# A change to a kernel

A Trainium2 kernel in Tile. Each change is traced through the code before it is run; then its result is given, and at the end why.

## The inputs

From the reference program:

~~~python
D_MODEL = 1024
BATCH = 1
SEQ = 256
DEPTH = 2
HEAD_DIM = 64
N_Q_HEADS = 8
N_KV_HEADS = 2
GQA_GROUP = N_Q_HEADS // N_KV_HEADS
ATTN_WIDTH = N_Q_HEADS * HEAD_DIM
KV_WIDTH = N_KV_HEADS * HEAD_DIM
N_CONV_GROUPS = 8
CONV_WIDTH = N_CONV_GROUPS * HEAD_DIM
MIX_WIDTH = ATTN_WIDTH + CONV_WIDTH
CONV_K = 3
WINDOW = 128
BLOCK = 128
D_FF = 2816
NORM_EPS = 1e-6
Q_END = ATTN_WIDTH
K_END = Q_END + KV_WIDTH
V_END = K_END + KV_WIDTH
CB_END = V_END + CONV_WIDTH
CC_END = CB_END + CONV_WIDTH
CH_END = CC_END + CONV_WIDTH
IN_WIDTH = CH_END
DEPTH_2 = 1
N_META = 16
GRID_W = 64
EPS = 1e-6
MLA_HEADS = 8
MLA_NOPE = 128
MLA_ROPE = 64
MLA_V = 128
MLA_Q_RANK = 256
MLA_KV_RANK = 256
MLA_WIDTH = MLA_HEADS * MLA_V
ROPE_BASE = 10000.0
Q_BLOCK = 128
NA_HEADS = 16
NA_HEAD_DIM = 64
NA_WIDTH = NA_HEADS * NA_HEAD_DIM
NA_WIN_R = 8
NA_WIN_C = 16
D_INNER = MLA_WIDTH + NA_WIDTH
IN_SIZES = (MLA_Q_RANK, MLA_KV_RANK, MLA_ROPE, MLA_WIDTH, NA_WIDTH, NA_WIDTH, NA_WIDTH, NA_WIDTH)
def setup_inputs(seed=0):
    out = dict(first_inputs(seed))
    for name, value in second_inputs(seed + 1).items():
        if name != "x":
            out[name + "_2"] = value
    return out
def setup_inputs(seed=0):
    import zlib
    import numpy as np
    out = dict(_drawn_inputs(seed))
    spreads = {}
    factors = {'attn_sink': 4.513,
     'norm_w_2': 6.012,
     'q_lat_norm_w_2': 8.0,
     'kv_lat_norm_w_2': 8.0,
     'mla_qn_w_2': 8.0,
     'mla_qpe_w_2': 8.0,
     'mla_kn_w_2': 8.0,
     'mla_kpe_w_2': 8.0,
     'na_q_norm_w_2': 8.0,
     'na_k_norm_w_2': 8.0,
     'na_meta_bias_2': 3.65}
    for name, (base, spread) in spreads.items():
        noise = np.random.default_rng([zlib.crc32(name.encode()), seed]).standard_normal(out[name].shape)
        drawn = base * np.exp(spread * noise) if base else spread * noise
        out[name] = jnp.asarray(drawn.astype(out[name].dtype))
    for name, factor in factors.items():
        out[name] = (out[name] * factor).astype(out[name].dtype)
    return out
~~~

## The kernel

This version passes the check below. Parts that the changes do not touch are left out, as marked.

~~~python
import math
from contextlib import ExitStack
import numpy as np
import concourse.bass as bass
import concourse.bacc as bacc
import concourse.tile as tile
from concourse import mybir
from concourse.bass_utils import run_bass_kernel_spmd
from concourse.masks import make_identity
F32 = mybir.dt.float32
F32R = mybir.dt.float32r
U32 = mybir.dt.uint32
AF = mybir.ActivationFunctionType
ALU = mybir.AluOpType
AX = mybir.AxisListType
PSUM = bass.MemoryType.PSUM
DRAM = bass.MemoryType.DRAM
ENG = mybir.EngineType
P = 128
D = 1024
T = 256
NM = 16
TK = T + NM
KT = D // P
DFF = 2816
NG = DFF // 256
NF = DFF // P
DEPTH = 2
NH = 8
EPS = 1e-6
BIG = 1.0e30
NAH = 16
DRN = 7
WARM = 28
G_F1, G_MX, G_F2 = 0, 16, 32
G_FIN, G_N2, G_CONV, G_LAT, G_HEAD = 48, 56, 64, 88, 92
G_ALL = 102
class Weave:
    def __init__(self, most=6):
        self.active, self.queue, self.most = [], [], most
    def add(self, gens):
        self.queue += gens
    def tick(self, start=1):
        for g in list(self.active):
            if next(g, self) is self:
                self.active.remove(g)
        while start and self.queue and len(self.active) < self.most:
            g = self.queue.pop(0)
            next(g)
            self.active.append(g)
            start -= 1
    def drain(self):
        while self.active or self.queue:
            self.tick()
class Kernel:
    def __init__(self, nc, tc, ctx, a):
        self.nc, self.tc, self.ctx, self.a = nc, tc, ctx, a
        pool = lambda name, **kw: ctx.enter_context(tc.tile_pool(name=name, **kw))
        self.cp = pool("cp", bufs=1)
        self.ring = pool("ring", bufs=1)
        self.xp = pool("xp", bufs=1)
        self.wp = pool("wp", bufs=1)
        self.sp = pool("sp", bufs=1)
        self.ps = pool("ps", bufs=1, space=PSUM)
        self.dp = pool("dp", bufs=1, space=DRAM)
        self.n = 0
        self.todo = []
    def nm(self, s):
        self.n += 1
        return f"{s}_{self.n}"
    def chunk(self, dt=F32, w=TK):
        return self.wp.tile([P, w], dt, tag="c", name=self.nm("c"), bufs=51)
    def small(self, w, tag="sm", p=P, bufs=24):
        return self.sp.tile([p, w], F32, tag=tag, name=self.nm(tag), bufs=bufs)
    def pp(self, dt=F32R):
        return self.wp.tile([P, 512], dt, tag="pp", name=self.nm("pp"), bufs=14)
    def ptile(self):
        return self.wp.tile([P, 384], F32, tag="p", name=self.nm("p"), bufs=6)
    def bank(self):
        return self.ps.tile([P, 512], F32, tag="ps", name=self.nm("ps"), bufs=8)
    def unit(self, src, pieces=1):
        nc = self.nc
        raw = self.ring.tile([P, 1024], F32, tag="wr", name=self.nm("wr"), bufs=5)
        h = self.ring.tile([P, 1024], F32R, tag="wh", name=self.nm("wh"), bufs=6)
        l = self.ring.tile([P, 1024], F32R, tag="wl", name=self.nm("wl"), bufs=6)
        n = 1024 // pieces
        for i in range(pieces):
            nc.sync.dma_start(out=raw[:, i * n:(i + 1) * n], in_=src[:, i * n:(i + 1) * n])
        for i in range(pieces):
            self.split(raw[:, i * n:(i + 1) * n], h[:, i * n:(i + 1) * n], l[:, i * n:(i + 1) * n])
        return h, l
    def mm3(self, out, a, b, start, stop, skip=False):
        mm = self.nc.tensor.matmul
        kw = dict(skip_group_check=True) if skip else {}
        mm(out, lhsT=a[0], rhs=b[0], start=start, stop=False, **kw)
        mm(out, lhsT=a[0], rhs=b[1], start=False, stop=False, **kw)
        mm(out, lhsT=a[1], rhs=b[0], start=False, stop=stop, **kw)
    def split(self, src, h, l):
        self.nc.scalar.copy(h, src)
        self.nc.vector.tensor_tensor(out=l, in0=src, in1=h.bitcast(F32), op=ALU.subtract)
    def consts(self):
        nc, cp, a = self.nc, self.cp, self.a
        t = lambda w, name, p=P, dt=F32: cp.tile([p, w] if isinstance(w, int) else [p] + w, dt, name=name)
        self.ident = t(P, "ident")
        make_identity(nc, self.ident)
        self.ones = t(P, "ones")
        nc.vector.memset(self.ones, 1.0)
        self.mhalf = t(4, "mhalf")
        nc.vector.memset(self.mhalf, -0.5)
        nc.scalar.copy(t(4, "act0"), self.mhalf)
        self.gains = t(G_ALL, "gains")
        nc.sync.dma_start(out=self.gains, in_=a["gains"])
    def warm(self, n):
        ps = self.bank()
        for _ in range(n):
            self.nc.tensor.transpose(ps[:, :P], self.ones, self.ident)
    def xT_load(self, q):
        nc = self.nc
        r = self.pp(F32)
        nc.sync.dma_start(out=r, in_=self.a["xT"][q])
        for i in range(2):
            k = 2 * q + i
            g = self.gains[:, G_F1 + k:G_F1 + k + 1]
            src = r[:, i * T:(i + 1) * T]
            nc.scalar.mul(self.xh[k][:, :T], src, g)
            nc.vector.scalar_tensor_tensor(out=self.xl[k][:, :T], in0=src, scalar=g, in1=self.xh[k][:, :T].bitcast(F32),
                                           op0=ALU.mult, op1=ALU.subtract)
    def load_x(self):
        nc = self.nc
        self.x = self.xp.tile([P, 2, D], F32, name="x")
        for t in range(2):
            nc.sync.dma_start(out=self.x[:, t, :], in_=self.a["x"][t])
        self.inv0 = [self.inv_tok(self.x[:, t, :], D) for t in range(2)]
    def late_consts(self):
        nc, cp, a = self.nc, self.cp, self.a
        t = lambda w, name, p=P, dt=F32: cp.tile([p, w] if isinstance(w, int) else [p] + w, dt, name=name)
        self.dist = t(384, "dist")
        nc.sync.dma_start(out=self.dist, in_=a["dist"])
        self.sink = t(DEPTH * NH, "sink")
        nc.sync.dma_start(out=self.sink, in_=a["sink"].partition_broadcast(P))
        self.sink8 = t(DEPTH * NH, "sink8")
        nc.vector.tensor_scalar(out=self.sink8, in0=self.sink, scalar1=8.0, scalar2=None, op0=ALU.mult)
        self.g2 = t(8, "g2")
        nc.vector.tensor_tensor(out=self.g2, in0=self.gains[:, G_FIN:G_FIN + 8], in1=self.gains[:, G_N2:G_N2 + 8], op=ALU.mult)
    def inv_tok(self, src, n, p=P):
        nc = self.nc
        s = self.small(2)
        for i in range(2):
            scr = self.pp(F32)
            nc.scalar.activation(scr[:p], src[:, i * 512:(i + 1) * 512], AF.Square, accum_out=s[:p, i:i + 1])
        nc.vector.tensor_tensor(out=s[:p, 0:1], in0=s[:p, 0:1], in1=s[:p, 1:2], op=ALU.add)
        return self.rs_tok(s[:, 0:1], n, p)
    def rs_tok(self, s, n, p=P):
        nc = self.nc
        m = self.small(1)
        nc.vector.tensor_scalar(out=m[:p], in0=s[:p], scalar1=1.0 / n, scalar2=EPS, op0=ALU.mult, op1=ALU.add)
        inv = self.small(1)
        nc.gpsimd.tensor_tensor(out=inv[:p], in0=m[:p], in1=self.mhalf[:p, :1], op=ALU.pow)
        return inv
    def new_xT(self):
        self.xh = [self.xp.tile([P, TK], F32R, tag=f"xh{k}", name=self.nm("xh")) for k in range(KT)]
        self.xl = [self.xp.tile([P, TK], F32R, tag=f"xl{k}", name=self.nm("xl")) for k in range(KT)]
    def xT_part(self, t, half, gain):
        nc = self.nc
        pss = [self.bank() for _ in range(2)]
        ks = [4 * half + i for i in range(4)]
        at = lambda i: pss[i // 2][:, (i % 2) * P:(i % 2 + 1) * P]
        cs = slice(t * P, (t + 1) * P)
        for i, k in enumerate(ks):
            nc.tensor.transpose(at(i), self.x[:, t, k * P:(k + 1) * P], self.ident)
        for i, k in enumerate(ks):
            nc.scalar.mul(self.xh[k][:, cs], at(i), gain[:, k:k + 1])
        for i, k in enumerate(ks):
            nc.vector.scalar_tensor_tensor(out=self.xl[k][:, cs], in0=at(i), scalar=gain[:, k:k + 1],
                                           in1=self.xh[k][:, cs].bitcast(F32), op0=ALU.mult, op1=ALU.subtract)
    def contract(self, items, finish, tail=4, mid=None):
        acc = {(t, half): self.bank() for half in range(2) for t in range(2)}
        n = len(items)
        got = {}
        def step(i, t, half):
            lh, w = got[i]
            self.mm3(acc[t, half], (lh[0][t], lh[1][t]),
                     (w[0][:, half * 512:half * 512 + 512], w[1][:, half * 512:half * 512 + 512]), i == 0, i == n - 1)
        for i in range(n - tail):
            got[i] = items[i]()
# ... lines 186 to 201 left out
        for half in range(2):
# ... lines 203 to 210 left out
    def flush(self, age=0):
        while self.todo and self.todo[0][0] + 1 >= age:
            self.todo.pop(0)[1]()
        for e in self.todo:
            e[0] += 1
    def residual(self, scale, gain, last=False):
        nc = self.nc
        def finish(t, half, acc):
            xs = self.x[:, t, half * 512:half * 512 + 512]
            if scale == 1.0:
# ... lines 221 to 223 left out
            if last:
                nc.sync.dma_start(out=self.a["out"][t, :, half * 512:half * 512 + 512], in_=xs)
                return
            if (t, half) == (0, 0):
                self.new_xT()
                self.inv = [None, None]
            self.todo.append([0, lambda: after(t, half)])
        def after(t, half):
            self.xT_part(t, half, gain)
            if half == 1:
                self.inv[t] = self.inv_tok(self.x[:, t, :], D)
        return finish
    def ffn(self, gu, wd, gain_next, extra=iter(()), first=False):
# ... lines 237 to 239 left out
        def act(j, banks):
            hs[j] = []
            inv = self.inv0
            for t in range(2):
                s = self.chunk()[:, :256]
                nc.scalar.activation(s, banks[t][:, :256], AF.Silu, scale=inv[t])
                h = self.chunk()[:, :256]
                nc.vector.scalar_tensor_tensor(out=h, in0=banks[t][:, 256:], scalar=inv[t], in1=s, op0=ALU.mult, op1=ALU.mult)
                hs[j].append(h)
        def mid(j):
            tb = self.bank()
            for t in range(2):
                for c in range(2):
                    nc.tensor.transpose(tb[:, c * 256 + t * P:c * 256 + (t + 1) * P], hs[j][t][:, c * P:(c + 1) * P], self.ident)
            hts[j] = self.pp(), self.pp()
            self.split(tb, *hts[j])
        def item(f):
            def get():
                w = self.unit(wd[f])
                o = (f % 2) * 256
                return tuple([x[:, o + t * P:o + (t + 1) * P] for t in range(2)] for x in hts[f // 2]), w
            return get
        down = None
        for j in range(NG):
            banks = [self.bank() for _ in range(2)]
            for q in range(4):
                if first and j == 0:
                    self.xT_load(q)
                u = self.unit(gu[j, q], 2 if first and j == 0 and q < 2 else 1)
                if first and j == 0 and q == 3:
                    self.load_x()
                for t in range(2):
                    for k in (2 * q, 2 * q + 1):
                        o = (k % 2) * 512
                        self.mm3(banks[t], (xh[k][:, t * P:(t + 1) * P], xl[k][:, t * P:(t + 1) * P]),
                                 (u[0][:, o:o + 512], u[1][:, o:o + 512]), k == 0, k == KT - 1)
                if j == 0 and q == 0 and not first:
                    self.flush()
                    self.inv0 = self.inv
                late = first and j == 1
                if late and q == 0:
                    act(0, prev)
                if q == (2 if late else 0) and j > 0:
                    mid(j - 1)
                for _ in range(2 * (q == 3) if late else (q in (1, 2) and 0 < j < NG - 1)):
                    if down is None:
                        down = self.contract([item(f) for f in range(NF)], self.residual(0.5, gain_next), mid=lambda: mid(NG - 1))
                    next(down)
            if first and j == 0:
                prev = banks
            else:
                act(j, banks)
            if j > 1:
                next(extra, None)
                next(extra, None)
        for _ in down:
            pass
    def bcast_inv(self, invs, width):
        nc = self.nc
        ps = self.bank()
        o = 0
        for inv, n in invs:
            dg = self.wp.tile([P, P], F32, tag="dg", name=self.nm("dg"), bufs=2)
            nc.vector.tensor_scalar(out=dg[:n, :n], in0=self.ident[:n, :n], scalar1=inv[:n], scalar2=None, op0=ALU.mult)
            nc.tensor.matmul(ps[:, o:o + n], lhsT=self.ones[:n, :], rhs=dg[:n, :n], start=True, stop=True)
            o += n
        return ps
    def proj_part(self, pr, ks):
        w, ps, n = pr
        for k in ks:
            self.mm3(ps[:, :n], (w[0][:, k * P:(k + 1) * P], w[1][:, k * P:(k + 1) * P]),
                     (self.xh[k][:, :n], self.xl[k][:, :n]), k == 0, k == KT - 1)
        return ps
    def proj(self, src, n):
        return self.proj_part((self.unit(src), self.bank(), n), range(KT))
    def proj_first(self, srcs):
        prs = [(self.unit(src), self.bank(), n) for src, n in srcs]
        for i, pr in enumerate(prs):
            self.proj_part(pr, range(4))
            if i == 1:
                self.flush()
        return [self.proj_part(pr, range(4, KT)) for pr in prs]
    def mixer(self, l, w_in, w_out, gain_next):
        nc = self.nc
        ib, ib2 = self.chunk()[:, :T], self.chunk()[:, :T]
        def scaled_split(ps):
            r = self.chunk()[:, :T]
            nc.vector.tensor_tensor(out=r, in0=ps[:, :T], in1=ib, op=ALU.mult)
            h, lo = self.chunk(F32R)[:, :T], self.chunk(F32R)[:, :T]
            self.split(r, h, lo)
            return h, lo
        cat, q, kv, wv = {}, {}, {}, Weave()
        def values(ps):
            vT = self.chunk()[:, :T]
            nc.vector.tensor_tensor(out=vT, in0=ps[:, :T], in1=ib, op=ALU.mult)
            kv["vT"] = vT
        def values2():
            pv = self.bank()
            for b in range(2):
                nc.tensor.transpose(pv[:, b * P:(b + 1) * P], kv["vT"][:, b * P:(b + 1) * P], self.ident)
            kv["v"] = self.chunk(F32R)[:, :T], self.chunk(F32R)[:, :T]
            self.split(pv[:, :T], *kv["v"])
# ... lines 342 to 407 left out
        def item(c):
            def get():
                w = self.unit(w_out[c])
                h, lo = cat[c]
                return ([h[:, t * P:(t + 1) * P] for t in range(2)], [lo[:, t * P:(t + 1) * P] for t in range(2)]), w
            return get
        p_k, p_q, p_v, p_q1 = self.proj_first([(w_in[c], T) for c in (0, 2, 1, 3)])
        inv = self.inv
        ps = self.bcast_inv([(inv[0], P), (inv[1], P)], T)
# ... lines 417 to 421 left out
        nc.scalar.activation(ib2, ps[:, :T], AF.Square)
        wv.add([soft(0, 0), soft(0, 1), soft(1, 0), soft(1, 1)])
        for c in (2, 3):
            q[c] = scaled_split(self.proj(w_in[2 + c], T))
            wv.add([soft(c, 0), soft(c, 1)])
            wv.tick()
        values2()
        for c in range(4):
            for _ in conv(c):
                wv.tick()
        out = self.contract([item(c) for c in (4, 5, 6, 7, 0, 1, 2, 3)], self.residual(1.0, gain_next))
        for _ in range(4):
            next(out)
            wv.tick()
        wv.drain()
        for _ in out:
            pass
    def rsqrt(self, m, p=P, w=TK):
        nc = self.nc
        y = self.chunk()[:p, :w]
        nc.scalar.activation(y, m, AF.Ln)
        nc.scalar.activation(y, y, AF.Exp, scale=-0.5)
        t = self.chunk()[:p, :w]
        nc.vector.tensor_tensor(out=t, in0=y, in1=y, op=ALU.mult)
        nc.vector.scalar_tensor_tensor(out=t, in0=t, scalar=-0.5, in1=m, op0=ALU.mult, op1=ALU.mult)
        nc.vector.scalar_tensor_tensor(out=y, in0=t, scalar=1.5, in1=y, op0=ALU.add, op1=ALU.mult)
        return y
    def block2_early(self):
        nc, cp, a, sp = self.nc, self.cp, self.a, self.sp
        t = lambda w, name, p=P, dt=F32: cp.tile([p, w] if isinstance(w, int) else [p] + w, dt, name=name)
        self.metaT = t([KT, NM], "metaT")
        nc.sync.dma_start(out=self.metaT, in_=a["metaT"])
        meta = [self.pp(F32) for _ in range(2)]
        s = t(2, "ms")
        for i in range(2):
            nc.sync.dma_start(out=meta[i][:NM], in_=a["meta"][:, i * 512:(i + 1) * 512])
            scr = self.pp(F32)
            nc.scalar.activation(scr[:NM], meta[i][:NM], AF.Square, accum_out=s[:NM, i:i + 1])
        nc.vector.tensor_tensor(out=s[:NM, 0:1], in0=s[:NM, 0:1], in1=s[:NM, 1:2], op=ALU.add)
        m = t(1, "mm")
        nc.vector.tensor_scalar(out=m[:NM], in0=s[:NM, 0:1], scalar1=1.0 / D, scalar2=EPS, op0=ALU.mult, op1=ALU.add)
        self.inv_meta = t(1, "minv")
        nc.gpsimd.tensor_tensor(out=self.inv_meta[:NM], in0=m[:NM], in1=self.mhalf[:NM, :1], op=ALU.pow)
        self.mbias = t(NAH * NM, "mbias")
        nc.sync.dma_start(out=self.mbias, in_=a["meta_bias"].partition_broadcast(P))
    def block2_tables(self):
        self.block2_early()
        yield
        yield from self.block2_consts()
        yield from self.bias_tables()
    def bias_tables(self):
        nc, a = self.nc, self.a
        self.scratch = self.dp.tile([NAH, DRN, 64 * P], F32, name="scratch")
        mask = self.cp.tile([P, P], F32, name="namask")
        nc.sync.dma_start(out=mask, in_=a["namask"])
        src = a["rel_bias"]
        flat = self.scratch.rearrange("(e h) r (q c) -> e q (h r) c", e=2, c=P)
        n = 8 * DRN
        for i in range(0, n, 4):
            tb = self.wp.tile([P, 2, TK], F32, tag="nb", name=self.nm("nb"), bufs=2).rearrange("p b c -> p (b c)")[:, :512]
            for e in range(2):
                sl = bass.AP(tensor=src.tensor, offset=src.offset + (e * n + i) * P, ap=[[0, 64], [1, 4 * P]])
                nc.gpsimd.dma_start(out=tb[64 * e:64 * e + 64], in_=sl)
            t3 = tb.rearrange("p (r c) -> p r c", c=P)
            nc.gpsimd.tensor_tensor(out=t3, in0=t3, in1=mask[:, None, :].to_broadcast([P, 4, P]), op=ALU.add)
            for e in range(2):
                nc.gpsimd.dma_start(out=flat[e][:, i:i + 4], in_=t3[64 * e:64 * e + 64])
            yield
    def block2_consts(self):
        nc, cp, a = self.nc, self.cp, self.a
        t = lambda w, name, p=P, dt=F32: cp.tile([p, w] if isinstance(w, int) else [p] + w, dt, name=name)
        self.cosT = self.chunk()
        nc.sync.dma_start(out=self.cosT, in_=a["cosT"])
        self.sinT = self.chunk()
        nc.sync.dma_start(out=self.sinT, in_=a["sinT"])
        self.perm = t(P, "perm")
        nc.sync.dma_start(out=self.perm, in_=a["perm"])
        self.ind1 = t([8, 16], "ind1")
        nc.sync.dma_start(out=self.ind1, in_=a["ind1"])
        self.ind2 = t([8, 16], "ind2")
        nc.sync.dma_start(out=self.ind2, in_=a["ind2"])
        self.id16 = t(16, "id16", 16, F32R)
        nc.vector.tensor_copy(out=self.id16, in_=self.ident[:16, :16])
        self.bt = t([8, P], "btr", 16, F32R)
        nc.vector.tensor_copy(out=self.bt.rearrange("r c (e p) -> r (c e) p", p=64), in_=self.ident[:16, :16, None].to_broadcast([16, 16, 64]))
        yield
        g = self.gains
        gh = G_HEAD
        self.gk = t(2, "gk")
        nc.vector.tensor_tensor(out=self.gk[:, 0:1], in0=g[:, gh:gh + 1], in1=g[:, gh + 2:gh + 3], op=ALU.mult)
        nc.vector.scalar_tensor_tensor(out=self.gk[:, 1:2], in0=g[:, gh + 6:gh + 7], scalar=0.125, in1=g[:, gh + 7:gh + 8], op0=ALU.mult, op1=ALU.mult)
        self.rope = {}
        for name, gi in (("q", 1), ("k", 3)):
            c = t(TK, "cos" + name)
            s = t(TK, "sin" + name)
            sw = gh + (8 if name == "q" else 9)
            nc.vector.tensor_scalar(out=c, in0=self.cosT, scalar1=g[:, gh + gi:gh + gi + 1], scalar2=None, op0=ALU.mult)
            nc.vector.tensor_scalar(out=s, in0=self.sinT, scalar1=g[:, sw:sw + 1], scalar2=None, op0=ALU.mult)
            self.rope[name] = (c, s)
            yield
    def block2(self, w2, wuq, wukv, wv, wo):
        nc = self.nc
        for k in range(KT):
            h, l = self.xh[k][:, T:TK], self.xl[k][:, T:TK]
            nw = self.gains[:, G_N2 + k:G_N2 + k + 1]
            nc.scalar.mul(h, self.metaT[:, k, :], nw)
            nc.vector.scalar_tensor_tensor(out=l, in0=self.metaT[:, k, :], scalar=nw, in1=h.bitcast(F32), op0=ALU.mult, op1=ALU.subtract)
        tb = self.cp.tile([P, TK], F32, name="totbc")
        et = self.cp.tile([P, TK], F32, name="epst")
        def totals():
            tot = []
            fg = [self.pp(F32) for _ in range(2)]
            for half in range(2):
                nc.sync.dma_start(out=fg[half], in_=self.a["final_norm"][half * 512:half * 512 + 512].partition_broadcast(P))
            for t in range(2):
                for half in range(2):
                    xs = self.x[:, t, half * 512:half * 512 + 512]
                    nc.vector.scalar_tensor_tensor(out=xs, in0=xs, scalar=inv1[t], in1=fg[half], op0=ALU.mult, op1=ALU.mult)
                inv2 = self.inv_tok(self.x[:, t, :], D)
                tt = self.small(1)
                nc.vector.tensor_tensor(out=tt, in0=inv1[t], in1=inv2, op=ALU.mult)
                tot.append(tt)
            return tot
        def raw(ps, n):
            r = self.chunk()[:, :n]
            nc.vector.tensor_tensor(out=r, in0=ps[:, :n], in1=tb[:, :n], op=ALU.mult)
            return r
        def copied(ps, n):
            r = self.chunk()[:, :n]
            nc.scalar.copy(r, ps[:, :n])
            return r
        def lat(pss, n):
            rs, sqs = [], []
            for c in range(2):
                r = copied(pss[c], n)
                s = self.chunk()[:, :n]
                nc.scalar.activation(s, pss[c][:, :n], AF.Square)
                rs.append(r)
                sqs.append(s)
            nc.vector.tensor_tensor(out=sqs[0], in0=sqs[0], in1=sqs[1], op=ALU.add)
            return rs, sqs[0]
        def lat_norm(rs, sq, n, g0):
# ... lines 564 to 569 left out
            for c in range(2):
                g = self.gains[:, g0 + c:g0 + c + 1]
                nc.vector.scalar_tensor_tensor(out=rs[c], in0=rs[c], scalar=g, in1=iv, op0=ALU.mult, op1=ALU.mult)
                h, l = self.chunk(F32R)[:, :n], self.chunk(F32R)[:, :n]
                self.split(rs[c], h, l)
                out.append((h, l))
            return out
        gate = []
        def squared(r, n):
            s = self.chunk()
            nc.scalar.activation(s[:, :n], r, AF.Square)
            if n < TK:
                nc.vector.memset(s[:, n:TK], 1.0)
            return s
        def stats(items, eps=None):
            ps = self.bank()
            for i, (r, n, two, c, s) in enumerate(items):
# ... lines 587 to 596 left out
            def spread(item):
                r, n, two, c, _ = item
                o = self.bank()
                lt = self.bt[:, c, :] if two else self.id16[:, c:c + 1].to_broadcast([16, P])
                nc.tensor.matmul(o[:, :n], lhsT=lt, rhs=h[:, :n], start=True, stop=False)
                nc.tensor.matmul(o[:, :n], lhsT=lt, rhs=l[:, :n], start=False, stop=True)
                return o[:, :n]
            return spread
        def halves(r):
            h, l = self.chunk(F32R)[:, :r.shape[1]], self.chunk(F32R)[:, :r.shape[1]]
            self.split(r, h, l)
            return h, l
        def normed(item, spread, gain=None):
            r = item[0]
            o = spread(item)
            if gain is None:
                nc.vector.tensor_tensor(out=r, in0=o, in1=r, op=ALU.mult)
            else:
                nc.vector.scalar_tensor_tensor(out=r, in0=r, scalar=gain, in1=o, op0=ALU.mult, op1=ALU.mult)
            return halves(r)
        def roped(item, spread, which):
            r, n = item[0], item[1]
            cs, sn = self.rope[which]
            ps = self.bank()
            nc.tensor.matmul(ps[:, :n], lhsT=self.perm, rhs=r, start=True, stop=True)
            t = self.chunk()[:, :n]
            nc.vector.tensor_tensor(out=t, in0=ps[:, :n], in1=sn[:, :n], op=ALU.mult)
            nc.vector.tensor_tensor(out=r, in0=r, in1=cs[:, :n], op=ALU.mult)
            nc.vector.tensor_tensor(out=r, in0=r, in1=t, op=ALU.add)
            o = spread(item)
            nc.vector.tensor_tensor(out=r, in0=o, in1=r, op=ALU.mult)
            return halves(r)
        kts = ((0, P), (P, P), (T, NM))
        kpe = []
        def mla_up(g):
            def up(u, j, x, n):
                ps = self.bank()
                for k in range(2):
                    o = j * 256 + k * P
                    self.mm3(ps[:, :n], (u[0][:, o:o + P], u[1][:, o:o + P]), x[k], k == 0, k == 1)
                r = copied(ps, n)
                return r, n, squared(ps[:, :n], n)
# ... lines 639 to 681 left out
            wv_.active.append(ready())
        def probs(src, dst, sc, mx, act):
            nm = self.small(1)
            nc.vector.tensor_scalar(out=nm, in0=mx, scalar1=-sc, scalar2=None, op0=ALU.mult)
            su = self.small(1)
            nc.scalar.activation(dst, src, AF.Exp, bias=nm, scale=sc, accum_out=su)
            rd = self.small(1)
            nc.vector.reciprocal(rd, su)
            if act:
                nc.scalar.mul(dst, dst, rd)
            else:
                nc.vector.tensor_scalar(out=dst, in0=dst, scalar1=rd, scalar2=None, op0=ALU.mult)
        def transposed(ps2):
            pa, pb = self.bank(), self.bank()
            for b in range(2):
                for i, (o, n) in enumerate(kts):
                    dst = pa[:, i * T + b * P:i * T + b * P + P] if i < 2 else pb[:NM, b * P:(b + 1) * P]
                    nc.tensor.transpose(dst, ps2[b][:, o:o + n], self.ident)
            h, l = self.pp(), self.pp()
            self.split(pa, h, l)
            h2, l2 = self.chunk(F32R)[:NM, :T], self.chunk(F32R)[:NM, :T]
            self.split(pb[:NM, :T], h2, l2)
            return [(h[:, :T], l[:, :T]), (h[:, T:], l[:, T:]), (h2, l2)]
        def pv(pts, v):
            po = self.bank()
            for i in range(3):
                self.mm3(po[:, :T], v[i], pts[i], i == 0, i == 2)
            return po
# ... lines 710 to 769 left out
        def na_bias(hd):
            bias = self.wp.tile([P, 2, TK], F32, tag="nb", name=self.nm("nb"), bufs=2)
            sc = self.scratch[hd]
            for b in range(2):
                for q in range(2):
                    r = 3 - 2 * b - q
                    src = bass.AP(tensor=sc.tensor, offset=sc.offset + r * 64 * P + 63, ap=[[P - 1, 64], [64 * P, 4], [1, 64]])
                    nc.gpsimd.dma_start(out=bias[64 * q:64 * q + 64, b, :T].rearrange("p (r c) -> p r c", c=64), in_=src)
                nc.gpsimd.tensor_copy(out=bias[:, b, T:TK], in_=self.mbias[:, hd * NM:(hd + 1) * NM])
            return bias
# ... lines 780 to 808 left out
        def item(c):
            def get():
                w = self.unit(wo[c])
                h, lo = y[c]
                return ([h[:, t * P:(t + 1) * P] for t in range(2)], [lo[:, t * P:(t + 1) * P] for t in range(2)]), w
            return get
# ... lines 815 to 823 left out
        def gates(n):
            for _ in range(n):
                ps = self.proj(w2[29 + g_at[0]], T)
                g = raw(ps, T)
                nc.scalar.activation(g, g, AF.Silu)
                gate.append(g)
                g_at[0] += 1
                tick()
        pg = self.proj(w2[29], T)
        ps = self.bcast_inv([(tot[0], P), (tot[1], P), (self.inv_meta, NM)], TK)
        nc.scalar.copy(tb, ps[:, :TK])
        kpe_r = raw(pk, TK)
        nc.vector.tensor_tensor(out=et, in0=tb, in1=tb, op=ALU.mult)
        nc.vector.reciprocal(et, et)
        nc.vector.tensor_scalar(out=et, in0=et, scalar1=EPS, scalar2=None, op0=ALU.mult)
        g = raw(pg, T)
        nc.scalar.activation(g, g, AF.Silu)
        gate.append(g)
        g_at[0] = 1
        gates(2)
# ... lines 844 to 846 left out
        for _ in mla_up(0):
            tick()
        gates(2)
        for _ in na_proj(0):
            tick()
        gates(2)
        for _ in mla_up(1):
            tick()
        gates(2)
        for _ in na_proj(1):
            tick()
        gates(4)
        for b in (2, 3):
            for _ in na_proj(b):
                tick()
        out = self.contract([item(c) for c in range(16)], self.residual(1.0, None, last=True))
        for c in range(12):
            while c not in y:
                tick()
            next(out)
            tick()
        wv_.drain()
        for _ in out:
            pass
    def run(self):
        a = self.a
        self.consts()
        self.new_xT()
        self.warm(WARM)
        g = self.gains
        for l in range(DEPTH):
            self.ffn(a["gu1"][l], a["wd1"][l], g[:, G_MX + 8 * l:G_MX + 8 * l + 8], first=l == 0)
            if l == 0:
                self.late_consts()
            self.mixer(l, a["w_in"][l], a["w_out"][l], g[:, G_F2 + 8 * l:G_F2 + 8 * l + 8])
            self.ffn(a["gu2"][l], a["wd2"][l], g[:, G_F1 + 8:G_F1 + 16] if l == 0 else self.g2,
                     self.block2_tables() if l == 0 else iter(()))
        self.block2(a["w_in2"], a["wuq"], a["wukv"], a["wv"], a["w_out2"])
def prepare(inp):
    f = np.float32
    A = {}
    x = np.asarray(inp["x"])[0]
    A["x"] = x.reshape(2, P, D)
    A["xT"] = x.T.reshape(4, 2, P, T).transpose(0, 2, 1, 3).reshape(4, P, 2 * T)
    cols = lambda v: np.asarray(v).reshape(-1, P).T
    conv = np.asarray(inp["conv_w"])
    lane = lambda v: np.tile(np.asarray(v)[0], P // np.asarray(v)[0].size)
    roll = lambda v: np.tile(np.concatenate([np.asarray(v)[0][32:], np.asarray(v)[0][:32]]), 2)
# ... lines 895 to 897 left out
    A["gains"] = np.concatenate(
        [cols(inp["ffn1_norm"]), cols(inp["mix_norm"]), cols(inp["ffn2_norm"]), cols(inp["final_norm"]),
         cols(inp["norm_w_2"]), cols(conv), cols(inp["q_lat_norm_w_2"]), cols(inp["kv_lat_norm_w_2"]),
         np.stack(heads, 1)], axis=1)
    assert A["gains"].shape == (P, G_ALL)
    def gu(wg, wu):
        w = np.stack([np.asarray(wg), np.asarray(wu)], 1)
        w = w.reshape(DEPTH, 2, 4, 2, P, NG, 256)
        return w.transpose(0, 5, 2, 4, 3, 1, 6).reshape(DEPTH, NG, 4, P, 1024)
    A["gu1"] = gu(inp["ffn1_wg"], inp["ffn1_wu"])
    A["gu2"] = gu(inp["ffn2_wg"], inp["ffn2_wu"])
    A["wd1"] = np.asarray(inp["ffn1_wd"]).reshape(DEPTH, NF, P, D)
    A["wd2"] = np.asarray(inp["ffn2_wd"]).reshape(DEPTH, NF, P, D)
    def chunks(w):
        return w.reshape(KT, P, -1, P).transpose(2, 1, 0, 3).reshape(-1, P, 1024)
    w_in = np.asarray(inp["w_in"])
    pair = np.concatenate([np.arange(64 * h, 64 * h + 64) for c in range(4) for h in (c, c + 4)])
    order = [np.arange(512, 640), np.arange(640, 768), pair]
    for c in range(4):
        for base in (1280, 1792, 768):
            order.append(np.arange(base + c * P, base + (c + 1) * P))
    order = np.concatenate(order)
    A["w_in"] = np.stack([chunks(w_in[l][:, order]) for l in range(DEPTH)])
    rows = np.concatenate([pair, np.arange(512, 1024)])
    A["w_out"] = np.asarray(inp["w_out"])[:, rows].reshape(DEPTH, KT, P, D)
    A["sink"] = np.asarray(inp["attn_sink"]).reshape(-1)
    i = np.arange(P)[:, None]
    j = np.arange(2 * P)[None]
    d = i + P - j
    d = np.where((d >= 0) & (d < P), d, BIG).astype(f)
# ... lines 928 to 933 left out
    o2 = [np.arange(256, 512), kpe, kpe, np.arange(0, 256), np.arange(2624, 3648), np.arange(1600, 2624),
          np.arange(3648, 4672), np.arange(576, 1600), np.arange(4672, 5696)]
    A["w_in2"] = chunks(w2[:, np.concatenate(o2)])
    uq = np.asarray(inp["w_uq_2"])[0].reshape(2, P, 8, 192)
    nope = uq[..., :128].transpose(1, 2, 0, 3)
    pe = uq[..., 128:].reshape(2, P, 4, 128).transpose(1, 2, 0, 3)
    wuq = np.concatenate([nope, pe], axis=1).reshape(P, 3, 1024)
    A["wuq"] = wuq.transpose(1, 0, 2)
    ukv = np.asarray(inp["w_ukv_2"])[0].reshape(2, P, 8, 256)
    A["wukv"] = ukv[..., :128].transpose(1, 2, 0, 3).reshape(P, 2, 1024).transpose(1, 0, 2)
    A["wv"] = ukv[..., 128:].reshape(2, P, 1024)
    A["w_out2"] = np.asarray(inp["w_out_2"])[0].reshape(16, P, D)
    rb = np.asarray(inp["na_rel_bias_2"])[0]
    pad = np.zeros((NAH, DRN, P), f)
    pad[:, :, 63 - 15:63 + 16] = rb[:, 4:4 + DRN]
    A["rel_bias"] = pad
    A["meta_bias"] = np.asarray(inp["na_meta_bias_2"])[0].reshape(-1)
    col = np.arange(64)
    c0 = np.clip(col - 8, 0, 48)
    ok = (col[None] >= c0[:, None]) & (col[None] < c0[:, None] + 16)
    mask = np.full((64, P), -BIG, f)
    for q in range(64):
        mask[q, 63 - q:127 - q] = np.where(ok[q], 0.0, -BIG)
    A["namask"] = np.tile(mask, (2, 1))
    inv_freq = f(10000.0) ** (-(np.arange(0, 64, 2, dtype=f) / f(64)))
    pos = np.concatenate([np.arange(NM, NM + T), np.arange(NM)]).astype(f)
    ang = (pos[:, None] * inv_freq[None]).astype(np.float64)
    A["cosT"] = np.tile(np.cos(ang).T.astype(f), (4, 1))
    A["sinT"] = np.tile(np.sin(ang).T.astype(f), (4, 1))
    perm = np.zeros((P, P), f)
    for b in range(2):
        for i in range(32):
            perm[64 * b + 32 + i, 64 * b + i] = -1.0
            perm[64 * b + i, 64 * b + 32 + i] = 1.0
    A["perm"] = perm
    ind1 = np.zeros((P, 8, 16), f)
    ind2 = np.zeros((P, 8, 16), f)
    for c in range(8):
        ind1[:, c, c] = 1.0 / 128
        ind2[:64, c, 2 * c] = 1.0 / 64
        ind2[64:, c, 2 * c + 1] = 1.0 / 64
    A["ind1"], A["ind2"] = ind1, ind2
    return {k: np.ascontiguousarray(v) for k, v in A.items()}
def build(nc, arrays):
    a = {k: nc.dram_tensor(k, v.shape, mybir.dt.from_np(v.dtype), kind="ExternalInput").ap() for k, v in arrays.items()}
    a["out"] = nc.dram_tensor("out", (2, P, D), F32, kind="ExternalOutput").ap()
    with tile.TileContext(nc) as tc, ExitStack() as ctx:
        with tc.manual_schedule(engines={ENG.PE, ENG.Pool, ENG.SP}):
            Kernel(nc, tc, ctx, a).run()
def kernel(**inputs):
    nc = bacc.Bacc("TRN2", target_bir_lowering=False, num_devices=1)
    arrays = prepare(inputs)
    build(nc, arrays)
    r = run_bass_kernel_spmd(nc, [arrays], core_ids=[0])
    return r.results[0]["out"].reshape(1, T, D)
~~~

## The check

Each version is built for the chip and then run in the instruction-level simulator with its race detector on. The run must end, and the outputs must be finite and agree with the reference within bounds. A version can fail by a data race, a semaphore race, a deadlock, NaN or inf, wrong values, a read of memory that it has not written, or a refusal by the build. The simulator fills memory that was never written with NaN and refuses most reads of bytes that still belong to an earlier tile. Tile gives a tile its slot at its first write; tiles of one tag take their slots in the order in which the code first writes them, while other ready work may be reordered; a deadlock over slots is found when the kernel is built. The race detector takes semaphore waits and drains, with what follows from them, as order. Queue order serves between TensorE's matmuls and transposes, except in the row-tile case below; on another engine it does not order a compute instruction's write after an earlier compute instruction's read, whatever the distance. It also counts as data races, when nothing orders them, two engines on one PSUM bank and 32-partition quadrant, reads included; two matmuls from different row tiles of one tiling mode into one bank and quadrant; and two Pool instructions in which different Q7 cores both read or both write the same 16 partitions, the cores being counted from each operand's start partition. A wait on an engine's compute instruction covers its earlier compute instructions. Most reads of SBUF or PSUM bytes last written under another tensor's name are refused, padding included.

## Change 1, to the kernel above

~~~diff
--- before.py
+++ after.py
@@ -32,6 +32,7 @@
 NAH = 16
 DRN = 7
 WARM = 28
+AHEAD, AHEAD_LOAD = 2, 4
 G_F1, G_MX, G_F2 = 0, 16, 32
 G_FIN, G_N2, G_CONV, G_LAT, G_HEAD = 48, 56, 64, 88, 92
 G_ALL = 102
@@ -52,8 +53,18 @@
     def drain(self):
         while self.active or self.queue:
             self.tick()
+class Ref:
+    def __init__(self, name, idx=()):
+        self.name, self.idx = name, idx
+    def __getitem__(self, i):
+        return Ref(self.name, self.idx + (i if isinstance(i, tuple) else (i,)))
 class Kernel:
-    def __init__(self, nc, tc, ctx, a):
+    def __init__(self, nc, tc, ctx, a, plan=None):
+        self.plan, self.asked = plan, []
+        self.at = self.n_load = self.n_split = 0
+        self.ahead, self.ahead_load = AHEAD, AHEAD_LOAD
+        self.pre = {}
+        self.raws, self.units = [], []
         self.nc, self.tc, self.ctx, self.a = nc, tc, ctx, a
         pool = lambda name, **kw: ctx.enter_context(tc.tile_pool(name=name, **kw))
         self.cp = pool("cp", bufs=1)
@@ -78,17 +89,48 @@
         return self.wp.tile([P, 384], F32, tag="p", name=self.nm("p"), bufs=6)
     def bank(self):
         return self.ps.tile([P, 512], F32, tag="ps", name=self.nm("ps"), bufs=8)
-    def unit(self, src, pieces=1):
-        nc = self.nc
-        raw = self.ring.tile([P, 1024], F32, tag="wr", name=self.nm("wr"), bufs=5)
-        h = self.ring.tile([P, 1024], F32R, tag="wh", name=self.nm("wh"), bufs=6)
-        l = self.ring.tile([P, 1024], F32R, tag="wl", name=self.nm("wl"), bufs=6)
-        n = 1024 // pieces
+    def unit(self, src, pieces=1, mid=lambda: None):
+        key = (src.name, src.idx)
+        if self.plan is None:
+            self.pre.pop(len(self.asked), lambda: None)()
+            self.asked.append((key, pieces))
+            raw, h, l = self.ring_tiles()
+            self.load(raw, key, pieces)
+            mid()
+            self.split(raw, h, l)
+            return h, l
+        i = self.at
+        self.at += 1
+        assert self.plan[i][0] == key, (i, key, self.plan[i])
+        n = len(self.plan)
+        while self.n_load < min(i + 1 + self.ahead + self.ahead_load, n):
+            self.pre.pop(self.n_load, lambda: None)()
+            raw = self.ring.tile([P, 1024], F32, tag="wr", name=self.nm("wr"), bufs=5)
+            self.load(raw, *self.plan[self.n_load])
+            self.raws.append(raw)
+            self.n_load += 1
+        mid()
+        while self.n_split < min(i + 1 + self.ahead, n):
+            raw, pc = self.raws.pop(0), self.plan[self.n_split][1]
+            h = self.ring.tile([P, 1024], F32R, tag="wh", name=self.nm("wh"), bufs=6)
+            l = self.ring.tile([P, 1024], F32R, tag="wl", name=self.nm("wl"), bufs=6)
+            w = 1024 // pc
+            for j in range(pc):
+                self.split(raw[:, j * w:(j + 1) * w], h[:, j * w:(j + 1) * w], l[:, j * w:(j + 1) * w])
+            self.units.append((h, l))
+            self.n_split += 1
+        return self.units.pop(0)
+    def load(self, raw, key, pieces):
+        src = self.a[key[0]]
+        for i in key[1]:
+            src = src[i]
+        w = 1024 // pieces
         for i in range(pieces):
-            nc.sync.dma_start(out=raw[:, i * n:(i + 1) * n], in_=src[:, i * n:(i + 1) * n])
-        for i in range(pieces):
-            self.split(raw[:, i * n:(i + 1) * n], h[:, i * n:(i + 1) * n], l[:, i * n:(i + 1) * n])
-        return h, l
+            self.nc.sync.dma_start(out=raw[:, i * w:(i + 1) * w], in_=src[:, i * w:(i + 1) * w])
+    def ring_tiles(self):
+        return (self.ring.tile([P, 1024], F32, tag="wr", name=self.nm("wr"), bufs=5),
+                self.ring.tile([P, 1024], F32R, tag="wh", name=self.nm("wh"), bufs=6),
+                self.ring.tile([P, 1024], F32R, tag="wl", name=self.nm("wl"), bufs=6))
     def mm3(self, out, a, b, start, stop, skip=False):
         mm = self.nc.tensor.matmul
         kw = dict(skip_group_check=True) if skip else {}
@@ -114,30 +156,35 @@
         ps = self.bank()
         for _ in range(n):
             self.nc.tensor.transpose(ps[:, :P], self.ones, self.ident)
-    def xT_load(self, q):
+    def load_x(self):
         nc = self.nc
-        r = self.pp(F32)
-        nc.sync.dma_start(out=r, in_=self.a["xT"][q])
+        self.x = self.xp.tile([P, 2, D], F32, name="x")
+        self.xt = [self.pp(F32) for _ in range(4)]
+        def piece(q):
+            self.pre[q] = lambda: nc.sync.dma_start(out=self.xt[q], in_=self.a["xT"][q])
+        def rows(t):
+            self.pre[4 + t] = lambda: nc.sync.dma_start(out=self.x[:, t, :], in_=self.a["x"][t])
+        for q in range(4):
+            piece(q)
+        for t in range(2):
+            rows(t)
+        self.inv0 = [None, None]
+    def xT_split(self, q):
+        nc = self.nc
         for i in range(2):
             k = 2 * q + i
             g = self.gains[:, G_F1 + k:G_F1 + k + 1]
-            src = r[:, i * T:(i + 1) * T]
+            src = self.xt[q][:, i * T:(i + 1) * T]
             nc.scalar.mul(self.xh[k][:, :T], src, g)
             nc.vector.scalar_tensor_tensor(out=self.xl[k][:, :T], in0=src, scalar=g, in1=self.xh[k][:, :T].bitcast(F32),
                                            op0=ALU.mult, op1=ALU.subtract)
-    def load_x(self):
-        nc = self.nc
-        self.x = self.xp.tile([P, 2, D], F32, name="x")
-        for t in range(2):
-            nc.sync.dma_start(out=self.x[:, t, :], in_=self.a["x"][t])
-        self.inv0 = [self.inv_tok(self.x[:, t, :], D) for t in range(2)]
     def late_consts(self):
         nc, cp, a = self.nc, self.cp, self.a
         t = lambda w, name, p=P, dt=F32: cp.tile([p, w] if isinstance(w, int) else [p] + w, dt, name=name)
         self.dist = t(384, "dist")
-        nc.sync.dma_start(out=self.dist, in_=a["dist"])
+        nc.gpsimd.dma_start(out=self.dist, in_=a["dist"])
         self.sink = t(DEPTH * NH, "sink")
-        nc.sync.dma_start(out=self.sink, in_=a["sink"].partition_broadcast(P))
+        nc.gpsimd.dma_start(out=self.sink, in_=a["sink"].partition_broadcast(P))
         self.sink8 = t(DEPTH * NH, "sink8")
         nc.vector.tensor_scalar(out=self.sink8, in0=self.sink, scalar1=8.0, scalar2=None, op0=ALU.mult)
         self.g2 = t(8, "g2")
@@ -263,11 +310,18 @@
         for j in range(NG):
             banks = [self.bank() for _ in range(2)]
             for q in range(4):
+                if first and j == 0 and q == 0:
+                    self.load_x()
+                    self.ahead, self.ahead_load = 0, 2
                 if first and j == 0:
-                    self.xT_load(q)
-                u = self.unit(gu[j, q], 2 if first and j == 0 and q < 2 else 1)
-                if first and j == 0 and q == 3:
-                    self.load_x()
+                    u = self.unit(gu[j, q], 2 if q < 2 else 1, lambda: self.xT_split(q))
+                else:
+                    u = self.unit(gu[j, q])
+                if first and j == 0 and q == 1:
+                    self.ahead_load = AHEAD_LOAD
+                if first and (j, q) in ((0, 3), (1, 0)):
+                    self.inv0[j] = self.inv_tok(self.x[:, j, :], D)
+                    self.ahead = j + 1
                 for t in range(2):
                     for k in (2 * q, 2 * q + 1):
                         o = (k % 2) * 512
@@ -450,11 +504,11 @@
         nc, cp, a, sp = self.nc, self.cp, self.a, self.sp
         t = lambda w, name, p=P, dt=F32: cp.tile([p, w] if isinstance(w, int) else [p] + w, dt, name=name)
         self.metaT = t([KT, NM], "metaT")
-        nc.sync.dma_start(out=self.metaT, in_=a["metaT"])
+        nc.gpsimd.dma_start(out=self.metaT, in_=a["metaT"])
         meta = [self.pp(F32) for _ in range(2)]
         s = t(2, "ms")
         for i in range(2):
-            nc.sync.dma_start(out=meta[i][:NM], in_=a["meta"][:, i * 512:(i + 1) * 512])
+            nc.gpsimd.dma_start(out=meta[i][:NM], in_=a["meta"][:, i * 512:(i + 1) * 512])
             scr = self.pp(F32)
             nc.scalar.activation(scr[:NM], meta[i][:NM], AF.Square, accum_out=s[:NM, i:i + 1])
         nc.vector.tensor_tensor(out=s[:NM, 0:1], in0=s[:NM, 0:1], in1=s[:NM, 1:2], op=ALU.add)
@@ -463,7 +517,7 @@
         self.inv_meta = t(1, "minv")
         nc.gpsimd.tensor_tensor(out=self.inv_meta[:NM], in0=m[:NM], in1=self.mhalf[:NM, :1], op=ALU.pow)
         self.mbias = t(NAH * NM, "mbias")
-        nc.sync.dma_start(out=self.mbias, in_=a["meta_bias"].partition_broadcast(P))
+        nc.gpsimd.dma_start(out=self.mbias, in_=a["meta_bias"].partition_broadcast(P))
     def block2_tables(self):
         self.block2_early()
         yield
@@ -473,7 +527,7 @@
         nc, a = self.nc, self.a
         self.scratch = self.dp.tile([NAH, DRN, 64 * P], F32, name="scratch")
         mask = self.cp.tile([P, P], F32, name="namask")
-        nc.sync.dma_start(out=mask, in_=a["namask"])
+        nc.gpsimd.dma_start(out=mask, in_=a["namask"])
         src = a["rel_bias"]
         flat = self.scratch.rearrange("(e h) r (q c) -> e q (h r) c", e=2, c=P)
         n = 8 * DRN
@@ -491,15 +545,15 @@
         nc, cp, a = self.nc, self.cp, self.a
         t = lambda w, name, p=P, dt=F32: cp.tile([p, w] if isinstance(w, int) else [p] + w, dt, name=name)
         self.cosT = self.chunk()
-        nc.sync.dma_start(out=self.cosT, in_=a["cosT"])
+        nc.gpsimd.dma_start(out=self.cosT, in_=a["cosT"])
         self.sinT = self.chunk()
-        nc.sync.dma_start(out=self.sinT, in_=a["sinT"])
+        nc.gpsimd.dma_start(out=self.sinT, in_=a["sinT"])
         self.perm = t(P, "perm")
-        nc.sync.dma_start(out=self.perm, in_=a["perm"])
+        nc.gpsimd.dma_start(out=self.perm, in_=a["perm"])
         self.ind1 = t([8, 16], "ind1")
-        nc.sync.dma_start(out=self.ind1, in_=a["ind1"])
+        nc.gpsimd.dma_start(out=self.ind1, in_=a["ind1"])
         self.ind2 = t([8, 16], "ind2")
-        nc.sync.dma_start(out=self.ind2, in_=a["ind2"])
+        nc.gpsimd.dma_start(out=self.ind2, in_=a["ind2"])
         self.id16 = t(16, "id16", 16, F32R)
         nc.vector.tensor_copy(out=self.id16, in_=self.ident[:16, :16])
         self.bt = t([8, P], "btr", 16, F32R)
@@ -532,7 +586,7 @@
             tot = []
             fg = [self.pp(F32) for _ in range(2)]
             for half in range(2):
-                nc.sync.dma_start(out=fg[half], in_=self.a["final_norm"][half * 512:half * 512 + 512].partition_broadcast(P))
+                nc.gpsimd.dma_start(out=fg[half], in_=self.a["final_norm"][half * 512:half * 512 + 512].partition_broadcast(P))
             for t in range(2):
                 for half in range(2):
                     xs = self.x[:, t, half * 512:half * 512 + 512]
@@ -875,13 +929,13 @@
         self.warm(WARM)
         g = self.gains
         for l in range(DEPTH):
-            self.ffn(a["gu1"][l], a["wd1"][l], g[:, G_MX + 8 * l:G_MX + 8 * l + 8], first=l == 0)
+            self.ffn(Ref("gu1")[l], Ref("wd1")[l], g[:, G_MX + 8 * l:G_MX + 8 * l + 8], first=l == 0)
             if l == 0:
                 self.late_consts()
-            self.mixer(l, a["w_in"][l], a["w_out"][l], g[:, G_F2 + 8 * l:G_F2 + 8 * l + 8])
-            self.ffn(a["gu2"][l], a["wd2"][l], g[:, G_F1 + 8:G_F1 + 16] if l == 0 else self.g2,
+            self.mixer(l, Ref("w_in")[l], Ref("w_out")[l], g[:, G_F2 + 8 * l:G_F2 + 8 * l + 8])
+            self.ffn(Ref("gu2")[l], Ref("wd2")[l], g[:, G_F1 + 8:G_F1 + 16] if l == 0 else self.g2,
                      self.block2_tables() if l == 0 else iter(()))
-        self.block2(a["w_in2"], a["wuq"], a["wukv"], a["wv"], a["w_out2"])
+        self.block2(*[Ref(n) for n in ("w_in2", "wuq", "wukv", "wv", "w_out2")])
 def prepare(inp):
     f = np.float32
     A = {}
@@ -974,12 +1028,24 @@
         ind2[64:, c, 2 * c + 1] = 1.0 / 64
     A["ind1"], A["ind2"] = ind1, ind2
     return {k: np.ascontiguousarray(v) for k, v in A.items()}
+class Stop(Exception):
+    pass
+MAN = {ENG.PE, ENG.Pool, ENG.SP, ENG.Activation, ENG.DVE}
 def build(nc, arrays):
+    try:
+        build1(bacc.Bacc("TRN2", target_bir_lowering=False, num_devices=1), arrays)
+    except Stop as e:
+        plan = e.args[0]
+    build1(nc, arrays, plan)
+def build1(nc, arrays, plan=None):
     a = {k: nc.dram_tensor(k, v.shape, mybir.dt.from_np(v.dtype), kind="ExternalInput").ap() for k, v in arrays.items()}
     a["out"] = nc.dram_tensor("out", (2, P, D), F32, kind="ExternalOutput").ap()
     with tile.TileContext(nc) as tc, ExitStack() as ctx:
-        with tc.manual_schedule(engines={ENG.PE, ENG.Pool, ENG.SP}):
-            Kernel(nc, tc, ctx, a).run()
+        with tc.manual_schedule(engines=MAN if plan else {ENG.PE, ENG.Pool, ENG.SP}):
+            k = Kernel(nc, tc, ctx, a, plan)
+            k.run()
+            if plan is None:
+                raise Stop(k.asked)
 def kernel(**inputs):
     nc = bacc.Bacc("TRN2", target_bir_lowering=False, num_devices=1)
     arrays = prepare(inputs)
~~~

### Trace

1. Hunks in order.
- `AHEAD, AHEAD_LOAD = 2, 4`: look-ahead depths.
- `Ref`, `__init__`: symbolic weight names, plan, counters `at`, `n_load`, `n_split`, the dict `pre`, lists `raws`, `units`.
- `unit`, `load`, `ring_tiles`: loads into tag `wr` (bufs=5) and splits into `wh`/`wl` (bufs=6) now run ahead of the caller.
- `load_x`, `xT_split`: four `pp` tiles for `xT` and the two rows of `x` are loaded through `pre` hooks on SP.
- `late_consts`, `block2_early`, `bias_tables`, `block2_consts`, `totals`: fp32 loads move from `nc.sync` to `nc.gpsimd`.
- `ffn`: first-trip depths, `mid` hook, `inv0[j]` computed at (0,3) and (1,0).
- `run`: passes `Ref` objects.
- `build`, `build1`: a first trace collects the plan and raises `Stop`; the second trace puts ScalarE and VectorE under `manual_schedule` too.

2. Plan and keys. `Ref("gu1")[l][j, q]` gives `idx=(l, j, q)`, and `load` applies `src = src[i]` three times to an array of shape (2, 11, 4, 128, 1024), leaving [128, 1024]. `wd[f]`, `w_in[c]`, `w2[29]` reduce likewise. Both traces run the same Python path, so `assert self.plan[i][0] == key` holds for the printed callers. The callers in `contract`, `conv`, `mla_up` and `na_proj` are partly left out.

3. First calls of `unit`, second trace. Loads run while `n_load < i + 1 + ahead + ahead_load`; splits while `n_split < i + 1 + ahead`.
- i=0, depths 0 and 2: loads L0..L2, each after `pre[0..2]`; `xT_split(0)`; split S0.
- i=1, depths 0 and 2: `pre[3]`, L3; `xT_split(1)`; S1. Then `ahead_load = 4`.
- i=2, depths 0 and 4: bound 7, so `pre[4]`, L4, `pre[5]`, L5, L6; `xT_split(2)`; S2.
- i=3: L7; `xT_split(3)`; S3; `inv_tok` of row 0; `ahead = 1`.
- i=4 (j=1, q=0), depths 1 and 4: bound 10, L8, L9; S4, S5; `inv_tok` of row 1; `ahead = 2`.
- i=5, depths 2 and 4: L10, L11; S6, S7.
- Middle trip i=40: L46, then S42.
- Last trip i=n-1: both bounds are capped at n, and `units.pop(0)` returns the last pair.

4. Are new names written before they are read? `xt[q]` is loaded by `pre[q]` at i=0 (q=0..2) or i=1 (q=3), and `xT_split(q)` runs at i=q after the load loop of that call. `x[:, 0, :]` and `x[:, 1, :]` are loaded at i=2 and first read at i=3 and i=4. `act(0, prev)` stands after the line `self.inv0[j] = self.inv_tok(...)` of trip (1,0), and `inv = self.inv0` is the same list, so both entries are tiles by then. The lambda over `q` is called inside the same `unit` call.

5. Does tag `wr` deadlock? At i=2 the loaded and unsplit raws are 2..6, five tiles. At i=3, L7 is traced before S3, with raws 3..7 in trace terms. At i=4, L9 is traced with raws 4..9 unsplit, six against bufs=5, and at i=5 raws 6..11. In steady state L(i+6) is traced before S(i+2), with raws i+2..i+6, five.
The count of six needs following. L9 takes a slot only when a raw tile is released; in ring order that is raw 4, freed by S4, traced later but on ScalarE and VectorE. L9 sits on SP and waits. S4 needs raw 4 (L4, far earlier on SP) and a `wh`/`wl` slot, the fifth of six, still fresh. Ahead of S4 on ScalarE and VectorE stand `xT_split(3)`, S3 and `inv_tok` of row 0, whose inputs `xt[3]`, raw 3 and `x[:, 0, :]` were issued on SP before L9. S4 can run, so L9 proceeds. At i=5, L10 needs S5, already traced; L11 needs S6. Ahead of S6 stand `inv_tok` of row 1 and `act(0, prev)`, which needs the matmuls of units 0..3 only. No wait leads back to L11, and no cycle forms. Tile assigns the slot at the first write, so a later-traced release is a legal wait where, as here, no wait leads back to the waiting write.

6. Do `wh`/`wl` deadlock with the engines in program order? At call i, S(i+2) is traced, and while the units are released in order it needs the slot of unit i-4. It is enough that all matmul readers of unit i-4 are traced before call i; S(i+2) blocks ScalarE and VectorE until they finish.
- `ffn`: each `u` is consumed right after its call. The down units ahead of the `contract` tail come from `next(down)`, one or two at a time.
- `proj_first` with four sources: `prs = [(self.unit(src), self.bank(), n) ...]` makes calls i..i+3 before any matmul. The last call splits unit i+5, so units i..i+5 are live: six, equal to bufs=6. S(i+5) needs unit i-1, the last unit of the previous `contract`, whose readers precede. The next call i+4 follows `return [self.proj_part(pr, range(4, KT)) ...]`.
- `contract` with `tail=4`: the printed `for i in range(n - tail)` fetches one unit per step. If the four tail units are held together the count is 4+2=6, which fits.
The tail of `contract` and the `proj_first` call of `block2` are left out; the printed lines hold at most four units.

7. Other waits under program order on ScalarE and VectorE. `proj_first` runs `proj_part(pr, range(4))` for two sources, then `self.flush()`, whose `xT_part` takes two banks and writes `xh[4..7]`. Four projection banks plus two make six of eight. The splits hoisted ahead of that flush wait only on SP loads and on earlier matmuls, not on the flush. For tags `c`, `pp`, `sm` and `ps`, first writes follow code order already; a new cycle would need a slot released by a later-traced instruction on the same engine as the waiting write. In the printed code `xt` adds four `pp` tiles, released by i=3, out of 14.

8. SP neighbours. With the constants gone, SP carries weight loads, the `pre` loads and the final `out` stores. All loads are traced before the last `contract` finishes, because L(n-1) is traced at call n-7. A load stalled on a `wr` slot holds back on SP only later loads and the final `out` stores.

9. Loads moved to `nc.gpsimd`. All are fp32 DRAM to fp32 SBUF, no transpose, no PSUM operand. The Trainium skill, "DMA: Bandwidth & Descriptors", states that plain copies may issue from GpSimd and only the transposing DMA is tied to SP or ACT. The broadcast sources repeat, which that page allows for a source. On Pool they queue with the `pow` of `rs_tok`. `cosT` and `sinT` wait for `c` slots and `fg` for `pp` slots; `fg` is traced in `totals`, whose call is left out. Each consumer reads a tile whose DMA Tile tracks with a semaphore. For these plain loads the Q7-core rule matters only through compute instructions on Pool, and none is added.

10. Races and values. No arithmetic changes: `xT_split` is the body of `xT_load`, and `split` covers the same column ranges with `w = 1024 // pc`. No manual wait is removed; reuse of ring slots goes through Tile's releases. PSUM accesses are unchanged and stay under Tile's bank tracking. Buffer counts are unchanged, so space does not grow.

11. Weighing. No fault is certain. The main risk is a slot deadlock at build, from `wh`/`wl` being exactly full or from the fixed order on ScalarE and VectorE in left-out code; second is a builder objection to the aborted first trace. The riskiest new access is S(i+5) in `proj_first`, closed by `bufs=6` against four held units plus `AHEAD` of 2, with L9 and L11 next, freed by S4 and S6 on other engines. The forecast is a pass, with deadlock the likeliest failure.

Verdict before the run: it passes the check (chance of passing: 62 in 100).

### Result

The version deadlocked.

~~~text
DeadlockException: Deadlock detected!
Tile wr_768_3500 (needed by I-3501, InstDMACopy from kernel.py::129) is waiting for a slot of tag 'wr' of pool 'ring' (bufs=5); all of that tag's slots are held by wr_744_3380, wr_747_3398, wr_750_3416, wr_753_3434, wr_762_3473.
Tile sink_3468 (needed by I-3470, InstTensorScalarPtr from kernel.py::573) is waiting for a slot of tag 'sink' (without tag= or offset=, a tile's tag is its name) of pool 'cp' (bufs=1); all of that tag's slots are held by sink_1683.
If the tiles on a line above must be live at the same time, raise bufs= for their tag or give some of them another tag.
  line 1052, in kernel: build(nc, arrays)
  line 1039, in build: build1(nc, arrays, plan)
  line 1043, in build1: with tile.TileContext(nc) as tc, ExitStack() as ctx:
~~~

## Trying a fix

The tag `sink` has one slot in `cp`. `late_consts` names a tile "sink" (`sink_1683`), and the rope loop of `block2_consts` forms "sin" + "k", so `sink_3468` shares that slot. Its writer, the VectorE `tensor_scalar` I-3470, runs in the second `ffn` of layer 0. Likely the left-out `soft` lines of `mixer` read `self.sink` again in layer 1, which releases the slot only later. Before the change VectorE could run that later work first. `MAN`, with `ENG.DVE`, fixes code order, so I-3470 blocks the work it waits for. Splits behind it then stop, and `wr_768_3500` finds the five `wr` slots held: a consequence. The two tables need separate tags. Renaming the rope table keeps the fixed order; "cosq", "cosk" and "sinq" collide with no printed name.

~~~diff
--- before.py
+++ after.py
@@ -568,5 +568,5 @@
         for name, gi in (("q", 1), ("k", 3)):
             c = t(TK, "cos" + name)
-            s = t(TK, "sin" + name)
+            s = t(TK, "rsin" + name)
             sw = gh + (8 if name == "q" else 9)
             nc.vector.tensor_scalar(out=c, in0=self.cosT, scalar1=g[:, gh + gi:gh + gi + 1], scalar2=None, op0=ALU.mult)
~~~

The rope table gets its own slot, so I-3470 no longer waits for `sink_1683`, and the splits that free `wr` slots can follow. The cost is one 64-byte slot per partition in `cp`; the printed tiles already come within about 700 bytes of the usable space, so an overflow is possible but unlikely. The larger risk is a second slot cycle in layer 1 or in `block2`, where the fixed order on ScalarE and VectorE meets left-out lines. Chance of passing: 70 in 100.

The patched version passed the check.

The patched version passed, which confirms that the shared tag was the fault and that no second slot cycle lay behind it; it was not run on a chip. Giving the rope table its own tag cures the fault for the check and keeps the fixed order on all five engines. It gives up only a small slot in `cp`. Renaming the tile of `late_consts` would serve as well. That `soft` reads `self.sink` in layer 1 remains a guess at left-out lines.

## Why change 1 failed

The message gives the deciding rule: without tag= or offset=, a tile's tag is its name. With one slot for a tag, as here in `cp`, the second tile of the tag therefore waits for the last use of the first. The names collided before the change too. What protected these lines was that VectorE stood outside `manual_schedule`, so later work could pass the waiting write. With `ENG.DVE` in `MAN` the wait is circular.

On a chip. The build stops while the instructions are being ordered, so no program exists and nothing reaches a chip.

The trace in hindsight. Step 7 examined program order only "For tags `c`, `pp`, `sm` and `ps`" and never visited pool `cp`. Its test, "a slot released by a later-traced instruction on the same engine as the waiting write", was close but too narrow, since the release may also stand on another engine that waits for later work of the blocked one; and it was not applied to the tags of `cp`. Step 9 passed through `late_consts` and `block2_consts` looking only at the moved loads: their legality, their `c` and `pp` slots and their semaphores. `self.sink` holds `DEPTH * NH` values, a hint that it serves both layers, while `block2_tables` is traced between the two mixers.

Step 11's "No fault is certain" therefore passed over a collision that stands in printed lines, and it placed the ordering risk "in left-out code". Step 7 also wrote that `xt` adds four `pp` tiles. The old `xT_load` already took one for each of its four calls, so the change alters when they are taken and not their number; the deadlock does not turn on it. The `wr` and `wh`/`wl` counts of steps 5 and 6 are unchanged in the patched version. Step 8's list of what SP carries left out the `gains` load, which stays on `nc.sync` in `consts`; the deadlock does not turn on it.

To carry over. When a change adds an engine to `manual_schedule`, spell out every tile name in the bufs=1 pools, including names built by concatenation, and look for two tiles with one tag. For each pair check whether the second tile's first write on that engine is traced before the first tile's last use. With more slots the same check applies when all of the tag's slots are held: at least one of the tiles that hold them must have its last use before the write, or on another engine and waiting for no later work of the blocked one.
